# A change to a kernel

A Trainium2 kernel in raw Bass. Each change is traced through the code before it is run; then its result is given, and at the end why.

## The inputs

From the reference program:

~~~python
D_MODEL = 1024
BATCH = 1
SEQ = 512
DEPTH = 1
CHUNK = 64
N_META = 16
Q_BLOCK = 128
HEAD_DIM = 64
H_SB = 8
H_DIFF = 4
D_SB = H_SB * HEAD_DIM
D_DIFF = H_DIFF * 2 * HEAD_DIM
D_MIX = D_SB + D_DIFF
D_IN = 3 * D_SB + 3 * D_DIFF
N_BUCKETS = 32
MAX_DISTANCE = 128
N_EXPERTS = 32
TOP_K = 4
D_FF = D_MODEL
SWIGLU_ALPHA = 1.702
SWIGLU_LIMIT = 7.0
EXPERT_BLOCK = 128
NORM_EPS = 1e-6
SUBLN_EPS = 1e-5
NEG_BIG = -1e30
kernel_name = "hymba_stickbreak_diffattn_gptoss_moe"
_drawn_inputs = setup_inputs
def setup_inputs(seed: int = 0) -> dict:
    key = jax.random.key(seed)
    ks = jax.random.split(key, 20)
    f32 = jnp.float32
    nrm = lambda k, shape, s: jax.random.normal(k, shape, f32) * s
    return {
        "x": nrm(ks[0], (BATCH, SEQ, D_MODEL), 1.0),
        "meta_tokens": nrm(ks[1], (N_META, D_MODEL), 1.0),
        "rel_bias": nrm(ks[2], (N_BUCKETS, H_DIFF), 0.3),
        "attn_norm": 1.0 + nrm(ks[3], (DEPTH, D_MODEL), 0.02),
        "w_in": nrm(ks[4], (DEPTH, D_MODEL, D_IN), D_MODEL ** -0.5),
        "w_out": nrm(ks[5], (DEPTH, D_MIX, D_MODEL), D_MIX ** -0.5),
        "lambda_q1": nrm(ks[6], (DEPTH, HEAD_DIM), 0.1),
        "lambda_k1": nrm(ks[7], (DEPTH, HEAD_DIM), 0.1),
        "lambda_q2": nrm(ks[8], (DEPTH, HEAD_DIM), 0.1),
        "lambda_k2": nrm(ks[9], (DEPTH, HEAD_DIM), 0.1),
        "subln_gain": 1.0 + nrm(ks[10], (DEPTH, 2 * HEAD_DIM), 0.02),
        "ffn_norm": 1.0 + nrm(ks[11], (DEPTH, D_MODEL), 0.02),
        "w_router": nrm(ks[12], (DEPTH, D_MODEL, N_EXPERTS), D_MODEL ** -0.5),
        "b_router": nrm(ks[13], (DEPTH, N_EXPERTS), 0.01),
        "w1": nrm(ks[14], (DEPTH, N_EXPERTS, D_MODEL, 2 * D_FF), D_MODEL ** -0.5),
        "b1": nrm(ks[15], (DEPTH, N_EXPERTS, 2 * D_FF), 0.01),
        "w2": nrm(ks[16], (DEPTH, N_EXPERTS, D_FF, D_MODEL), D_FF ** -0.5),
        "b2": nrm(ks[17], (DEPTH, N_EXPERTS, D_MODEL), 0.01),
        "final_norm": 1.0 + nrm(ks[18], (D_MODEL,), 0.02),
    }
def setup_inputs(seed=0):
    import zlib
    import numpy as np
    out = dict(_drawn_inputs(seed))
    spreads = {}
    factors = {'lambda_k2': 4.229, 'b1': 8.0, 'b2': 8.0, 'final_norm': 2.905}
    for name, (base, spread) in spreads.items():
        noise = np.random.default_rng([zlib.crc32(name.encode()), seed]).standard_normal(out[name].shape)
        drawn = base * np.exp(spread * noise) if base else spread * noise
        out[name] = __import__('jax').numpy.asarray(drawn.astype(out[name].dtype))
    for name, factor in factors.items():
        out[name] = (out[name] * factor).astype(out[name].dtype)
    return out
~~~

## The kernel

This version passes the check below. Parts that the changes do not touch are left out, as marked.

~~~python
import numpy as np
import concourse.bass as bass
from concourse import mybir
from contextlib import ExitStack
F32 = mybir.dt.float32
BF16 = mybir.dt.bfloat16
I32 = mybir.dt.int32
U32 = mybir.dt.uint32
ACT = mybir.ActivationFunctionType
ALU = mybir.AluOpType
AX = mybir.AxisListType
P = 128
D = 1024
KT = D // P
T = 512
TT = T // P
META = 16
NKEY = META + T
HD = 64
HS, HF = 8, 4
NE, TOPK = 32, 4
SLOTS = 32
Q = P // SLOTS
QD = D // Q
THR = T // SLOTS
AHEAD = 64
MAXBLK = (T * TOPK + NE * (SLOTS - 1)) // SLOTS
# ... lines 28 to 36 stand in the diff
LAMBDA_INIT = 0.2
HID_LIMIT, HID_ALPHA = 7.0, 1.702
STRIDE = 17
C_ID, C_SLOT, C_EXP, C_D, C_B, C_R, C_CM, C_CA = 0, 128, 160, 161, 162, 163, 164, 165
# ... lines 41 to 44 left out
B_MASK, B_TRI, B_ONE, B_TOK = 0, 128, 256, 384
# ... lines 46 to 86 left out
        self.eng, self.sem, self.n = eng, sem, 0
# ... lines 88 to 91 left out
def build(nc, I, out):
    ctx = ExitStack()
    with ctx:
        def sb(name, shape, dt=F32):
            return ctx.enter_context(nc.sbuf_tensor("sb_" + name, shape, dt))
        def sem(name):
            return ctx.enter_context(nc.semaphore(name))
        btab = nc.dram_tensor("btab", [HF, P, NREL], F32, kind="Internal")
        xfd = nc.dram_tensor("xfd", [Q * T + P, QD], F32, kind="Internal").ap()
        acc = nc.dram_tensor("accd", [T + SLOTS, D], F32, kind="Internal").ap()
        def token_tile(table, t):
            return table[Q * P * t:Q * P * (t + 1), :].rearrange("(p c) n -> p (c n)", c=Q)
        arena = sb("arena", [P, 6 * CH])
        def slot(i):
            return arena[:, i * CH:(i + 1) * CH].rearrange("p (h k n) -> p h k n", h=2, k=KT)
        def w1t(par):
            return arena[:, 3 * par * CH:(3 * par + 2) * CH].rearrange("p (k n) -> p k n", k=KT)
# ... lines 109 to 123 stand in the diff
        ofs += 10 * P
        oflat = dif[:, ofs:ofs + HF * TT * P]
# ... lines 126 to 132 left out
        assert ofs <= CH
        fgain = arena[:, 0:D]
        fh = arena[:, D:5 * D].rearrange("p (t d) -> p t d", t=TT)
        fsq = arena[:, 5 * D:9 * D].rearrange("p (t d) -> p t d", t=TT)
        wo = slot(2)
        o = 3 * CH
        qs = arena[:, o:o + 4 * T].rearrange("p (f q) -> p f q", f=4)
# ... lines 140 to 146 stand in the diff
        o += KT * NKEY
        nT = arena[:, o:o + KT * NKEY].rearrange("p (k n) -> p k n", k=KT)
        mixT = arena[:, o:o + KT * T].rearrange("p (k n) -> p k n", k=KT)
        cstage = arena[:, o:o + NCB]
        o += KT * NKEY
        vreg = arena[:, o:o + 5 * D]
        v = vreg.rearrange("p (t d) -> p t d", t=5)
        o += 5 * D
        bias = arena[:, o:o + HF * NKEY].rearrange("p (h c) -> p h c", h=HF)
        bchunk = arena[0:NE, o:o + D]
        mid = arena[0:NE, o + D:o + D + D // 2].bitcast(BF16)
        o += HF * NKEY
# ... lines 159 to 175 left out
        def turned(o):
            return work[:, o:o + QD].rearrange("p (j n) -> p j n", j=2)
# ... lines 178 to 213 left out
        later1, strib, onesb = cb[:, B_MASK:B_MASK + P], cb[:, B_TRI:B_TRI + P], cb[:, B_ONE:B_ONE + P]
        ca = sb("ca", [P, NCA])
        ident = ca[:, C_ID:C_ID + P]
# ... lines 217 to 240 left out
        PS = ctx.enter_context(nc.psum_tensor("PS", [P, 8, 512], F32))
        PF = PS[:, :, :].rearrange("p b n -> p (b n)")
        ca_in, cb_in, gain_in, meta_in = sem("ca_in"), sem("cb_in"), sem("gain_in"), sem("meta_in")
        x_in = [sem(f"x_in{t}") for t in range(TT)]
        w_in_full = [sem(f"w_in_full{g}") for g in range(6)]
# ... lines 246 to 248 left out
        consts_ready, ss_done, xn_done = sem("consts_ready"), sem("ss_done"), sem("xn_done")
        rinv_ready, eps_ready = sem("rinv_ready"), sem("eps_ready")
        tr_done, nT_ready = sem("tr_done"), sem("nT_ready")
# ... lines 252 to 258 stand in the diff
        lam_exp = sem("lam_exp")
        lo_done = sem("lo_done")
        sc_done, sc_ready, p_ready, a_ready = sem("sc_done"), sem("sc_ready"), sem("p_ready"), sem("a_ready")
        aT_done, aTx_ready, aTm_ready, o_done = sem("aT_done"), sem("aTx_ready"), sem("aTm_ready"), sem("o_done")
# ... lines 263 to 280 left out
        w1_read, w2_read = sem("w1_read"), sem("w2_read")
        gat_ready, sig_ready, hid_step, act_ready = sem("gat_ready"), sem("sig_ready"), sem("hid_step"), sem("act_ready")
# ... lines 283 to 290 stand in the diff
            return I["w1"][e, c * QD:(c + 1) * QD, :].rearrange("(p j) n -> p j n", j=2)
# ... lines 292 to 296 left out
        def _(sp):
            sp.dma_start(mx, I["meta_tokens"]).then_inc(meta_in, 16)
            sp.dma_start(gain, I["attn_norm"].to_broadcast([P, D])).then_inc(gain_in, 16)
# ... lines 300 to 302 left out
            for j, n in enumerate(("lambda_q1", "lambda_k1", "lambda_q2", "lambda_k2")):
                sp.dma_start(lamv[:, j, :], I[n].to_broadcast([P, HD])).then_inc(lam_in, 16)
            for g in range(6):
                sp.dma_start(slot(g // 2)[:, g % 2], I["w_in"][:, g * 512:(g + 1) * 512]
                             .rearrange("(k p) n -> p k n", p=P)).then_inc(w_in_full[g], 16)
            sp.wait_ge(brow_ready, 2)
            sp.dma_start(btab.ap(), brow.unsqueeze(1).to_broadcast([HF, P, NREL])).then_inc(btab_out, 16)
            sp.wait_ge(btab_out, 16)
# ... lines 311 to 320 stand in the diff
            sp.dma_start(br, I["b_router"].to_broadcast([P, NE])).then_inc(rout_in, 16)
# ... lines 322 to 325 left out
            sp.dma_start(gain, I["ffn_norm"].to_broadcast([P, D])).then_inc(gain_in, 16)
# ... lines 327 to 332 stand in the diff
                sp.wait_ge(h_ready, 2 * (t + 1))
# ... lines 334 to 338 left out
            sp.dma_start(acc[T:T + SLOTS, :], h[0:SLOTS, 0, :]).then_inc(h_out, 16)
            sp.dma_start(xfd[Q * T:Q * T + P, :], stage[1][:, 0:QD]).then_inc(xf_out[TT - 1], 16)
# ... lines 341 to 367 left out
            sp.dma_start(fgain, I["final_norm"].to_broadcast([P, D])).then_inc(acc_in, 16)
# ... lines 369 to 376 left out
        def _(pool):
# ... lines 378 to 387 stand in the diff
                src = I["b1"][:, c * D:(c + 1) * D] if c < 2 else I["b2"]
                pool.dma_start(bchunk, src).then_inc(bch_in, 16)
                pool.wait_ge(bch_in, 16 * (c + 1))
                cols = slice(c * D, (c + 1) * D)
                step(nc.gpsimd.tensor_copy(low[:, cols], bchunk))
                step(nc.gpsimd.tensor_tensor(bchunk, bchunk, low[:, cols], ALU.subtract))
# ... lines 394 to 398 left out
            pool.wait_ge(ball_ready, 1)
# ... lines 400 to 411 stand in the diff
                pool.wait_ge(list_ready, n + 1)
# ... lines 413 to 450 left out
        def _(act):
            step = Steps(act, act_step)
            def rsqrt(src, y, n, eps):
                rows = slice(0, src.shape[0])
                step(nc.scalar.activation(y, src, ACT.Ln, scale=1.0 / n, bias=eps[rows]))
                act.activation(y, y, ACT.Exp, scale=-0.5).then_inc(rinv_ready, 1)
# ... lines 457 to 462 left out
            def nT_copy(i):
                act.wait_ge(tr_done, i + 1)
                s = 2 * (i % 4)
                rows = META if i == 0 else P
                c0 = 0 if i == 0 else META + (i - 1) * P
                act.activation(nT[:, :, c0:c0 + rows].rearrange("p (b k) n -> p b k n", b=2),
                               PS[:, s:s + 2, :].rearrange("p b (k n) -> p b k n", k=4)[:, :, :, 0:rows],
                               ACT.Copy).then_inc(nT_ready, 1)
            act.wait_ge(eps_ready, 3)
            for i in range(5):
                rows = META if i == 0 else P
# ... lines 474 to 476 left out
                act.activation(PS[0:rows, 2 * (i % 4):2 * (i % 4) + 2, :],
                               srcs[i].rearrange("p (b n) -> p b n", b=2), ACT.Square,
                               accum_out=ss[0:rows, i:i + 1]).then_inc(ss_done, 1)
            act.wait_ge(ss_done, 5)
# ... lines 481 to 539 stand in the diff
                for s in range(2):
                    sc = scb[i % 4][:, s, 0:w]
                    act.activation(sc, sc, ACT.Exp, scale=-1.0, bias=nmd[:, i % 4, s:s + 1],
                                   accum_out=rsd[:, i % 4, s:s + 1]).then_inc(p_ready, 1)
            def diff_copies(i):
                t = i % TT
                act.wait_ge(aT_done, i + 1)
                act.activation(aTb[i % 2][:, 0:t + 1, :],
                               PS[:, 4, 0:(t + 1) * P].rearrange("p (b q) -> p b q", q=P),
                               ACT.Copy).then_inc(aTx_ready, 1)
            def diff_squares(i):
# ... lines 551 to 573 left out
            for t in range(TT):
# ... lines 575 to 579 left out
                act.activation(stT[t % 2].rearrange("p (b k) n -> p b k n", b=2),
                               PS[:, 4:6, :].rearrange("p b (k n) -> p b k n", k=4),
                               ACT.Copy).then_inc(xfT_ready, 1)
# ... lines 583 to 591 left out
            def sigmoid(n, b):
                act.wait_ge(gat_ready, n + 1)
                act.activation(PS[:, 2 + b, 0:QD], gat[b], ACT.Sigmoid, scale=HID_ALPHA).then_inc(sig_ready, 1)
# ... lines 595 to 621 left out
        def _(dve):
# ... lines 623 to 627 left out
            def rsqrt(src, y, n, eps, ready, count):
                rows = slice(0, src.shape[0])
                dve.wait_ge(ready, count)
# ... lines 631 to 634 left out
            def rsqrt_units(src, y, nx, ny, n, eps, ready, count):
                dve.wait_ge(ready, count)
# ... lines 637 to 644 left out
            nc.vector.tensor_copy(identb, ident).then_inc(consts_ready, 1)
# ... lines 646 to 648 left out
            for i in range(5):
                rows = META if i == 0 else P
# ... lines 651 to 654 left out
                nc.vector.scalar_tensor_tensor(stage[i % 2][0:rows, :], srcs[i], rinv[0:rows, i:i + 1],
                                               gain[0:rows, :], ALU.mult, ALU.mult).then_inc(xn_done, 1)
# ... lines 657 to 661 left out
            for j in range(2):
# ... lines 663 to 683 stand in the diff
                        for c in range(3):
                            step(nc.vector.tensor_copy(v[0:META, 4, c0 + c * P:c0 + (c + 1) * P],
                                                       PS[c * 32:c * 32 + META, b, 0:P]))
                        nc.vector.tensor_copy(v[0:META, 4, c0 + 3 * P:c0 + 4 * P],
# ... lines 688 to 709 stand in the diff
                lo = w - P * TT if w > 512 else 0
# ... lines 711 to 715 left out
                bt = bias[:, hh, NKEY - w:NKEY]
                n = 2 * (i % 2)
                if lo:
                    for s in range(2):
                        nc.vector.tensor_tensor_reduce(
                            scb[c][:, s, 0:lo], PS[:, 5, s * META:(s + 1) * META], bt[:, 0:lo], 1.0, FAR,
# ... lines 722 to 729 left out
            def difference(i):
                w = META + P * (i % TT + 1)
# ... lines 732 to 737 left out
                nc.vector.scalar_tensor_tensor(p0, p1, rid[:, c, 2:3], p0, ALU.mult, ALU.add)\
# ... lines 739 to 761 stand in the diff
                if i + 1 < HF * TT:
# ... lines 763 to 767 left out
            rsqrt_units(ssd, rinvd, nxd, nyd, 2 * HD, 1e-5, rinv_ready, 2)
            dve.wait_ge(o_kept, HF * TT)
            for hh in range(HF):
                o4 = oall[:, hh * TT:(hh + 1) * TT, :]
                nc.vector.tensor_tensor(
                    o4, o4, rinvd[:, hh * TT:(hh + 1) * TT].unsqueeze(2).to_broadcast([P, TT, P]),
# ... lines 774 to 832 left out
            nc.vector.tensor_scalar(keyd, ident[0:NE, 0:NE], code, None, ALU.mult).then_inc(code_ready, 1)
# ... lines 834 to 842 left out
            nc.vector.tensor_scalar(keyd, ident[0:NE, 0:NE], place, None, ALU.mult).then_inc(place_ready, 1)
# ... lines 844 to 907 left out
            def outputs(n, b):
                dve.wait_ge(y_done, n + 1)
                dve.wait_ge(added, n + 1)
                for c in range(Q):
                    rows = slice(c * SLOTS, (c + 1) * SLOTS)
                    nc.vector.tensor_scalar(yb[b][:, c * QD:(c + 1) * QD], PS[rows, 4, 0:QD],
                                            gates[rows, bass.ds(n, 1)], None, ALU.mult).then_inc(y_ready, 1)
# ... lines 915 to 953 left out
        def _(pe):
            mm = nc.tensor.matmul
            pe.wait_ge(consts_ready, 2)
            for i in range(5):
                rows = META if i == 0 else P
                pe.wait_ge(xn_done, i + 1)
                if i >= 4:
                    pe.wait_ge(nT_ready, i - 3)
                for k in range(KT):
                    last = nc.tensor.transpose(PS[:, 2 * (i % 4) + k // 4, (k % 4) * P:(k % 4) * P + rows],
                                               stage[i % 2][0:rows, k * P:(k + 1) * P], ident[0:rows, 0:rows])
                last.then_inc(tr_done, 1)
            pe.wait_ge(hot_in, 32)
            pe.wait_ge(nT_ready, 5)
            for b in range(2):
# ... lines 969 to 986 stand in the diff
                    elif g in (1, 4):
                        n = NKEY // 2
                        mm(PS[:, b, 0:n], w[:, k, f * P:(f + 1) * P], nT[:, k, 0:n], **io)
                        last = mm(PS[:, b + 1, 0:n], w[:, k, f * P:(f + 1) * P], nT[:, k, n:NKEY], **io)
                    elif f < 4:
                        last = mm(PS[:, b, :], nT[:, k, META + f * P:META + (f + 1) * P], w[:, k, :], **io)
                    else:
# ... lines 994 to 1059 stand in the diff
                    rows = slice(s * HD, (s + 1) * HD)
                    qh = qd[rows, hh, t * P:(t + 1) * P]
                    if lo:
                        if s == 1:
                            pe.wait_ge(lo_done, 2 * hh + 1)
                        mm(PS[:, 5, s * META:(s + 1) * META], qh, kT[rows, 4 + hh, 0:lo],
                           start=True, stop=True).then_inc(lo_done, 1)
                    last = mm(PS[:, b0 + s, 0:w - lo], qh, kT[rows, 4 + hh, lo:w], start=True, stop=True)
                    if s == 0:
                        last.then_inc(sc_done, 1)
                last.then_inc(sc_done, 1)
            def diff_values(i):
# ... lines 1072 to 1078 stand in the diff
                for b in range(t + 1):
                    nc.tensor.transpose(PS[:, 4, b * P:(b + 1) * P],
                                        a[:, META + b * P:META + (b + 1) * P], ident)
                nc.tensor.transpose(PS[0:META, 6 + i % 2, 0:P], a[:, 0:META], ident)\
                    .then_inc(aT_done, 1)
            def diff_product(i):
                hh, t = i // TT, i % TT
                pe.wait_ge(aTx_ready, i + 1)
                pe.wait_ge(aTm_ready, i + 1)
                for j, b in enumerate([*range(t + 1), 4]):
# ... lines 1089 to 1109 stand in the diff
                if i + 3 < HF * TT:
                    diff_scores(i + 3)
                diff_product(i)
            def out_part(u, k0, k1):
                t, n = u // 2, u % 2
                for k in range(k0, k1):
                    last = mm(PS[:, u % 4, :], mixT[:, k, t * P:(t + 1) * P], wo[:, n, k, :],
                              start=k == 0, stop=k == KT - 1)
                return last
            def out_tile(t):
                for u in (2 * t, 2 * t + 1):
                    if u >= 4:
# ... lines 1122 to 1127 stand in the diff
            for hh in range(HF):
                pe.wait_ge(on_ready, hh + 1)
                for t in range(TT):
                    last = nc.tensor.transpose(PS[:, 4 + hh, t * P:(t + 1) * P], oall[:, hh * TT + t, :], ident)
                last.then_inc(oT_done, 1)
            pe.wait_ge(diff_ready, HF)
            def turn_tokens(t):
# ... lines 1135 to 1137 left out
                for k in range(KT):
# ... lines 1139 to 1168 left out
            mm(PS[0:NE, 7, 0:NE], onesf, keyd, start=True, stop=True).then_inc(codes_done, 1)
            pe.wait_ge(place_ready, 1)
            mm(PS[0:NE, 7, 0:NE], onesf, keyd, start=True, stop=True).then_inc(places_done, 1)
            pe.wait_ge(nb_ready, 1)
            mm(PS[0:NE, 7, 0:2], later, nb2, start=True, stop=True).then_inc(bs_done, 1)
# ... lines 1174 to 1178 left out
            mm(PS[0:1, 4, NE:2 * NE], ee[:, 0:1], at, start=True, stop=True).then_inc(tab_done, 1)
# ... lines 1180 to 1289 left out
~~~

## The check

Each version is built for the chip and then run in the instruction-level simulator with its race detector on. The run must end, and the outputs must be finite and agree with the reference within bounds. A version can fail by a data race, a semaphore race, a deadlock, NaN or inf, wrong values, a read of memory that it has not written, or a refusal by the build. The simulator fills memory that was never written with NaN and refuses most reads of bytes that still belong to an earlier tile.

## Change 1, to the kernel above

~~~diff
--- before.py
+++ after.py
@@ -28,9 +28,10 @@
 NG = MAXBLK + 7
 CH = 8192
 WID = [META + P * (t + 1) for t in range(TT)]
-OFF = [sum(WID[t + 1:]) for t in range(TT)]
 ZW = sum(WID)
-WTW = 5 * 512
+HALVES = ((3, 0), (2, 1))
+HW = ZW // 2
+ROUNDS = HS
 REL0 = NKEY - 1
 NREL = 656
 NEG, FAR = -1e30, 3e38
@@ -109,15 +110,14 @@
         def w2t(par):
             return arena[:, (3 * par + 2) * CH:(3 * par + 3) * CH].rearrange("p (k n) -> p k n", k=KT)
         stick = arena[:, 0:CH]
-        ub = [stick[:, i * ZW:(i + 1) * ZW] for i in range(2)]
-        sgb = [stick[:, (2 + i) * ZW:(3 + i) * ZW] for i in range(3)]
-        pref = stick[:, 5 * ZW:6 * ZW + 1]
+        ub, pref = stick[:, 0:ZW], stick[:, ZW:2 * ZW + 1]
+        sgb = [stick[:, 2 * ZW + 4 + i * ZW:2 * ZW + 4 + (i + 1) * ZW] for i in range(2)]
+        o = 4 * ZW + 4
+        wTx, wTd, wTm = (stick[:, o + a * P:o + b * P].rearrange("p (b q) -> p b q", q=P)
+                         for a, b in ((0, 6), (6, 10), (10, 14)))
+        assert o + 14 * P <= CH
         dif = arena[:, CH:2 * CH]
         scb = [dif[:, 2 * i * NKEY:2 * (i + 1) * NKEY].rearrange("p (s n) -> p s n", s=2) for i in range(4)]
-        wTb = [arena[:, 2 * CH + i * WTW:2 * CH + (i + 1) * WTW] for i in range(2)]
-        wTx = [x[:, 0:4 * T].rearrange("p (b q) -> p b q", b=TT) for x in wTb]
-        wTd = [x.rearrange("p (b q) -> p b q", b=TT) for x in wTb]
-        wTm = [x[:, 4 * T:5 * T] for x in wTb]
         ofs = 8 * NKEY
         aTb = [dif[:, ofs + i * 5 * P:ofs + (i + 1) * 5 * P].rearrange("p (b q) -> p b q", b=5)
                for i in range(2)]
@@ -140,7 +140,8 @@
         o += 4 * T
         qd = arena[:, o:o + 4 * T].rearrange("p (f q) -> p f q", f=4)
         o += 4 * T
-        zmask = arena[:, o:o + ZW]
+        zmask = [arena[:, o + i * ZW:o + (i + 1) * ZW] for i in range(2)]
+        assert o + 2 * ZW <= 4 * CH
         o = 4 * CH
         h = arena[:, o:o + TT * D].rearrange("p (t d) -> p t d", t=TT)
         kT = arena[:, o:o + KT * NKEY].rearrange("p (f n) -> p f n", f=KT)
@@ -252,7 +253,7 @@
         brow_mm, brow_ready, ball_ready = sem("brow_mm"), sem("brow_ready"), sem("ball_ready")
         zeros_ready, masked = sem("zeros_ready"), sem("masked")
         proj_done, q_ready, kv_ready = sem("proj_done"), sem("q_ready"), sem("kv_ready")
-        z_done = [sem("z_done0"), sem("z_done1")]
+        z_done, zlo_done, mix_kept = sem("z_done"), sem("zlo_done"), sem("mix_kept")
         u_ready, sg_ready, scan_done, w_ready = sem("u_ready"), sem("sg_ready"), sem("scan_done"), sem("w_ready")
         tp_done, wa_ready, wd_ready = sem("tp_done"), sem("wa_ready"), sem("wd_ready")
         pv_done, stick_ready = sem("pv_done"), sem("stick_ready")
@@ -283,8 +284,22 @@
         actT_done, actT_ready, y_ready, y_out = sem("actT_done"), sem("actT_ready"), sem("y_ready"), sem("y_out")
         acc_in, fin_sq, fin_ready, out_out = sem("acc_in"), sem("fin_sq"), sem("fin_ready"), sem("out_out")
         fin_sq_odd = sem("fin_sq_odd")
-        units = [(g, i) for g in range(6) for i in range(5 if g in (2, 5) else 4)]
+        units = [(g, i) for g in range(3) for i in range(5 if g == 2 else 4)]
+        units += [(g, i) for i in range(4) for g in (3, 4, 5)] + [(5, 4)]
         is_q = [g in (0, 3) for g, _ in units]
+        EARLY = 8
+        banks = [(2 * (u % 4), 2 * (u % 4) + 1) if g == 1 else (2 * (u % 4),)
+                 for u, (g, _) in enumerate(units[:EARLY])]
+        banks += [(3,), (4,), (5,), (3,), (4,)]
+        banks += [(5,), (3, 4), (5,), (3,), (4, 5), (3,)] * 2 + [(4,)]
+        PSTEPS = KT * (len(units) - EARLY)
+        def evicted(u):
+            return sum(is_q[:u + 1]) if is_q[u] else u + 1 - sum(is_q[:u + 1])
+        def before_in_banks(u):
+            return max((x for x in range(u) if set(banks[x]) & set(banks[u])), default=None)
+        def place_of(r, j):
+            return min(28 + (5 * (6 * r + j) + 1) // 2, PSTEPS)
+        FIRST_SCORES = 20
         MT = (1, 2, 3, 4)
         block = ctx.enter_context(nc.Block())
         def w1v(e, c):
@@ -311,10 +326,11 @@
             sp.wait_ge(ball_ready, 1)
             sp.dma_start(bias, bass.AP(btab, REL0 - META - (T - P), [[NREL - 1, P], [P * NREL, HF], [1, NKEY]]))\
                 .then_inc(bias_in, 16)
-            sp.wait_ge(stick_ready, HS // 2)
+            sp.wait_ge(proj_done, len(units))
             for n in range(2):
                 sp.dma_start(wo[:, n], I["w_out"][:, n * 512:(n + 1) * 512]
                              .rearrange("(k p) n -> p k n", p=P)).then_inc(wo_full, 16)
+            sp.wait_ge(stick_ready, ROUNDS)
             for c in range(2):
                 sp.dma_start(w1t(0)[:, 2 * c:2 * c + 2, :], w1v(0, c)).then_inc(w1_full[0][c], 16)
             sp.dma_start(wr, I["w_router"].rearrange("(k p) e -> p k e", p=P)).then_inc(rout_in, 16)
@@ -327,6 +343,7 @@
             sp.wait_ge(oT_done, HF)
             for c in range(2, 4):
                 sp.dma_start(w1t(0)[:, 2 * c:2 * c + 2, :], w1v(0, c)).then_inc(w1_full[0][c], 16)
+            sp.wait_ge(mix_kept, 1)
             for c in range(2):
                 sp.dma_start(w1t(1)[:, 2 * c:2 * c + 2, :], w1v(1, c)).then_inc(w1_full[1][c], 16)
             for t in range(TT):
@@ -378,10 +395,12 @@
             step = Steps(pool, pool_step)
             pool.dma_start(cstage, I["cb"]).then_inc(cb_in, 16)
             zero = Steps(pool, zeros_ready)
-            zero(nc.gpsimd.memset(zmask, 0.0))
+            zero(nc.gpsimd.memset(arena[:, 3 * CH + 8 * T:3 * CH + 8 * T + 2 * ZW], 0.0))
             pool.wait_ge(consts_ready, 2)
-            for t in range(TT):
-                zero(nc.gpsimd.tensor_copy(zmask[:, OFF[t] + WID[t] - P:OFF[t] + WID[t]], later1))
+            for half, tiles in enumerate(HALVES):
+                for s in range(2):
+                    for end in (WID[tiles[0]], HW):
+                        zero(nc.gpsimd.tensor_copy(zmask[half][:, s * HW + end - P:s * HW + end], later1))
             step(nc.gpsimd.memset(ball[:, :], 0.0))
             low = ball[0:NE, :]
             for c in range(3):
@@ -400,12 +419,13 @@
             pool.wait_ge(bias_in, 16)
             nc.gpsimd.memset(bias[0:HD, :, NKEY - HD:NKEY], -NEG).then_inc(masked, 1)
             pool.wait_ge(masked, 1)
-            pool.wait_ge(proj_done, sum(g < 4 for g, _ in units))
+            pool.wait_ge(proj_done, EARLY)
+            zero(nc.gpsimd.memset(wTm, 0.0))
+            pool.wait_ge(proj_done, len(units))
             for i in range(2):
                 zero(nc.gpsimd.memset(aTb[i][:, 4, :], 0.0))
-            pool.wait_ge(proj_done, len(units))
-            for i in range(2):
-                zero(nc.gpsimd.memset(wTm[i], 0.0))
+            pool.wait_ge(stick_ready, ROUNDS)
+            nc.gpsimd.tensor_copy(mixT[:, 0:4, :], qs).then_inc(mix_kept, 1)
             def gather(n, b):
                 if not (isinstance(n, int) and n == 0):
                     pool.wait_ge(gather_turn, n)
@@ -481,59 +501,66 @@
             rsqrt(ss, rinv, D, eps6)
             for i in range(5):
                 nT_copy(i)
-            for u, (g, f) in enumerate(units):
-                if not is_q[u]:
-                    continue
-                act.wait_ge(proj_done, u + 1)
-                b = 2 * (u % 4)
-                if g == 0:
-                    act.activation(qs[:, f, :], PS[:, b, :], ACT.Copy).then_inc(q_ready, 2)
-                    continue
-                act.activation(qd[:, f, :], PS[:, b, :], ACT.Copy, scale=-(HD ** -0.5)).then_inc(q_ready, 2)
+            def query_copies(u0, u1):
+                for u in range(u0, u1):
+                    if not is_q[u]:
+                        continue
+                    g, f = units[u]
+                    act.wait_ge(proj_done, u + 1)
+                    if g == 0:
+                        act.activation(qs[:, f, :], PS[:, banks[u][0], :], ACT.Copy).then_inc(q_ready, 1)
+                    else:
+                        act.activation(qd[:, f, :], PS[:, banks[u][0], :], ACT.Copy, scale=-(HD ** -0.5))\
+                            .then_inc(q_ready, 1)
+            query_copies(0, EARLY)
             act.wait_ge(lam_exp, 1)
             act.activation(lsum, lsum, ACT.Exp).then_inc(lam_exp, 1)
-            def stick_gates(hh):
-                z = PF[:, 3 * (hh % 2) * 512:3 * (hh % 2) * 512 + ZW]
-                act.wait_ge(z_done[hh % 2], hh // 2 + 1)
-                if hh >= 2:
-                    act.wait_ge(scan_done, hh - 1)
-                act.activation(ub[hh % 2], z, ACT.Sigmoid, scale=-(HD ** -0.5)).then_inc(u_ready, 1)
-                if hh >= 3:
-                    act.wait_ge(tp_done, 4 * (hh - 2))
-                act.activation(sgb[hh % 3], z, ACT.Sigmoid, scale=HD ** -0.5).then_inc(sg_ready, 1)
-            def stick_copies(hh):
-                w = wTd[hh % 2]
-                turned = PS[:, 6, :].rearrange("p (b q) -> p b q", b=TT)
-                act.wait_ge(tp_done, 4 * hh + 1)
-                if hh == 0:
-                    act.wait_ge(zeros_ready, 9)
-                act.activation(w[:, 0:3, P:2 * P], turned[:, 0:3, :], ACT.Copy).then_inc(wa_ready, 1)
-                act.activation(w[:, 0, 3 * P:4 * P], turned[:, 3, :], ACT.Copy).then_inc(wa_ready, 1)
-                act.wait_ge(tp_done, 4 * hh + 2)
-                act.activation(wTm[hh % 2][0:META, :], PS[0:META, 7, :], ACT.Copy).then_inc(wa_ready, 1)
-                act.wait_ge(tp_done, 4 * hh + 3)
-                act.activation(w[:, 0:2, 2 * P:3 * P], turned[:, 0:2, :], ACT.Copy).then_inc(wa_ready, 1)
-            def stick_out(f):
-                act.wait_ge(pv_done, f + 1)
-                act.activation(mixT[:, f, :], PS[:, 6, :], ACT.Copy).then_inc(stick_ready, 1)
+            def stick_gates(r, out, scale, ready):
+                out2 = out.rearrange("p (s n) -> p s n", s=2)
+                act.activation(out2[:, :, 0:512], PS[:, 0:2, :], ACT.Sigmoid, scale=scale).then_inc(ready, 1)
+                act.activation(out2[:, :, 512:HW], PS[:, 2, 0:2 * (HW - 512)].rearrange("p (s n) -> p s n", s=2),
+                               ACT.Sigmoid, scale=scale).then_inc(ready, 1)
+            def stick_stay(r):
+                act.wait_ge(z_done, 2 * r + 2)
+                if r >= 1:
+                    act.wait_ge(scan_done, r)
+                stick_gates(r, ub, -(HD ** -0.5), u_ready)
+            def stick_take(r):
+                if r >= 2:
+                    act.wait_ge(tp_done, 4 * (r - 1))
+                stick_gates(r, sgb[r % 2], HD ** -0.5, sg_ready)
+            def turned(n):
+                return PS[:, 6 + n % 2, :].rearrange("p (b q) -> p b q", q=P)
+            done = EARLY
             act.preload_act_table(ACT.Sigmoid)
-            stick_gates(0)
-            stick_gates(1)
-            stick_copies(0)
-            stick_gates(2)
-            stick_copies(1)
-            stick_gates(3)
-            for f in range(2, HS // 2):
-                stick_gates(2 * f)
-                stick_out(f - 2)
-                stick_copies(2 * f - 2)
-                stick_gates(2 * f + 1)
-                stick_copies(2 * f - 1)
-            stick_out(HS // 2 - 2)
-            act.preload_act_table_set("natural_log_exp_and_others")
-            stick_copies(HS - 2)
-            stick_copies(HS - 1)
-            stick_out(HS // 2 - 1)
+            stick_stay(0)
+            stick_take(0)
+            for r in range(ROUNDS):
+                upto = EARLY + place_of(r, 0) // KT
+                query_copies(done, upto)
+                done = upto
+                if r + 1 < ROUNDS:
+                    stick_stay(r + 1)
+                act.wait_ge(tp_done, 4 * r + 1)
+                act.activation(wTx[:, 0:4, :], turned(5 * r), ACT.Copy).then_inc(wa_ready, 1)
+                if r + 1 < ROUNDS:
+                    stick_take(r + 1)
+                else:
+                    act.preload_act_table_set("natural_log_exp_and_others")
+                act.wait_ge(tp_done, 4 * r + 2)
+                act.activation(wTx[:, 4:6, :], turned(5 * r + 1)[:, 0:2, :], ACT.Copy).then_inc(wa_ready, 1)
+                upto = EARLY + place_of(r, 3) // KT
+                query_copies(done, upto)
+                done = upto
+                act.wait_ge(tp_done, 4 * r + 4)
+                if r == 0:
+                    act.wait_ge(zeros_ready, 10)
+                act.activation(wTm[0:META, :, :], turned(5 * r + 3)[0:META, :, :], ACT.Copy).then_inc(wa_ready, 1)
+                act.wait_ge(pv_done, r + 1)
+                low, high = sorted(HALVES[r % 2])
+                act.activation(qs[:, r // 2, :].rearrange("p (t q) -> p t q", q=P)[:, low:high + 1:high - low, :],
+                               turned(5 * r + 4)[:, 0:2, :], ACT.Copy).then_inc(stick_ready, 1)
+            query_copies(done, len(units))
             def diff_exp(i):
                 w = META + P * (i % TT + 1)
                 act.wait_ge(sc_ready, 2 * i + 2)
@@ -663,21 +690,18 @@
                 step(nc.vector.tensor_tensor(lamv[:, 2 * j, :], lamv[:, 2 * j, :], lamv[:, 2 * j + 1, :], ALU.mult))
                 step(nc.vector.reduce_sum(lsum[:, j:j + 1], lamv[:, 2 * j, :], AX.X))
             nc.vector.tensor_scalar(gcol, gcol, 1.0 - LAMBDA_INIT, None, ALU.mult).then_inc(lam_exp, 1)
-            first = True
-            for u, (g, f) in enumerate(units):
-                if is_q[u]:
-                    continue
-                dve.wait_ge(proj_done, u + 1)
-                if first:
-                    dve.wait_ge(nT_ready, 5)
-                    dve.wait_ge(xn_done, 5)
-                    first = False
-                b = 2 * (u % 4)
-                if g in (1, 4):
-                    ft = f + (0 if g == 1 else 4)
-                    nc.vector.tensor_copy(kT[:, ft, :].rearrange("p (b n) -> p b n", b=2),
-                                          PS[:, b:b + 2, 0:NKEY // 2]).then_inc(kv_ready, 1)
-                else:
+            def kept_copies(u0, u1):
+                for u in range(u0, u1):
+                    if is_q[u]:
+                        continue
+                    g, f = units[u]
+                    dve.wait_ge(proj_done, u + 1)
+                    b = banks[u][0]
+                    if g in (1, 4):
+                        ft = f + (0 if g == 1 else 4)
+                        nc.vector.tensor_copy(kT[:, ft, :].rearrange("p (b n) -> p b n", b=2),
+                                              PS[:, b:b + 2, 0:NKEY // 2]).then_inc(kv_ready, 1)
+                        continue
                     c0 = 0 if g == 2 else 512
                     if f == 4:
                         step(nc.vector.memset(v[:, 4, c0:c0 + 512], 0.0))
@@ -688,22 +712,38 @@
                                               PS[96:96 + META, b, 0:P]).then_inc(kv_ready, 1)
                     else:
                         nc.vector.tensor_copy(v[:, f, c0:c0 + 512], PS[:, b, :]).then_inc(kv_ready, 1)
+            dve.wait_ge(nT_ready, 5)
+            dve.wait_ge(xn_done, 5)
+            done = EARLY + FIRST_SCORES // KT
+            kept_copies(0, done)
             dve.wait_ge(lam_exp, 2)
             step(nc.vector.tensor_tensor(nlam, lsum[:, 1:2], lsum[:, 0:1], ALU.subtract))
             step(nc.vector.tensor_scalar(nlam, nlam, -LAMBDA_INIT, None, ALU.add))
-            def stick_weights(hh):
-                dve.wait_ge(u_ready, hh + 1)
-                if hh >= 1:
-                    dve.wait_ge(w_ready, hh)
-                nc.vector.tensor_tensor_scan(pref[:, 0:ZW][:, ::-1], ub[hh % 2][:, ::-1], zmask[:, ::-1], 1.0,
+            def stick_weights(r):
+                dve.wait_ge(u_ready, 2 * r + 2)
+                if r >= 1:
+                    dve.wait_ge(w_ready, r)
+                nc.vector.tensor_tensor_scan(pref[:, 0:ZW][:, ::-1], ub[:, ::-1], zmask[r % 2][:, ::-1], 1.0,
                                              ALU.mult, ALU.max).then_inc(scan_done, 1)
-                dve.wait_ge(scan_done, hh + 1)
-                dve.wait_ge(sg_ready, hh + 1)
-                nc.vector.tensor_tensor(sgb[hh % 3], sgb[hh % 3], pref[:, 1:ZW + 1], ALU.mult).then_inc(w_ready, 1)
-            def stick_own(hh):
-                dve.wait_ge(tp_done, 4 * hh + 4)
-                nc.vector.tensor_tensor(wTd[hh % 2][:, :, 0:P], PS[:, 7, :].rearrange("p (b q) -> p b q", b=TT),
-                                        strib.unsqueeze(1).to_broadcast([P, TT, P]), ALU.mult).then_inc(wd_ready, 1)
+                dve.wait_ge(scan_done, r + 1)
+                dve.wait_ge(sg_ready, 2 * r + 2)
+                nc.vector.tensor_tensor(sgb[r % 2], sgb[r % 2], pref[:, 1:ZW + 1], ALU.mult).then_inc(w_ready, 1)
+            step(nc.vector.memset(pref[:, ZW:ZW + 1], 1.0))
+            dve.wait_ge(zeros_ready, 9)
+            stick_weights(0)
+            for r in range(ROUNDS):
+                upto = EARLY + place_of(r, 0) // KT
+                kept_copies(done, upto)
+                done = upto
+                if r + 1 < ROUNDS:
+                    stick_weights(r + 1)
+                upto = EARLY + place_of(r, 2) // KT
+                kept_copies(done, upto)
+                done = upto
+                dve.wait_ge(tp_done, 4 * r + 3)
+                nc.vector.tensor_tensor(wTd, PS[:, 6 + r % 2, :].rearrange("p (b q) -> p b q", q=P),
+                                        strib.unsqueeze(1).to_broadcast([P, 4, P]), ALU.mult).then_inc(wd_ready, 1)
+            kept_copies(done, len(units))
             def scores(i):
                 hh, t, c = i // TT, i % TT, i % 4
                 w = META + P * (t + 1)
@@ -739,23 +779,16 @@
                     .then_inc(a_ready, 1)
             def meta_copy(i):
                 dve.wait_ge(aT_done, i + 1)
+                if i == 0:
+                    dve.wait_ge(zeros_ready, 12)
                 nc.vector.tensor_copy(aTb[i % 2][0:META, 4, :], PS[0:META, 6 + i % 2, 0:P])\
                     .then_inc(aTm_ready, 1)
             def keep(i):
                 dve.wait_ge(o_done, i + 1)
                 nc.vector.tensor_scalar(oall[:, i, :], PS[:, 6 + i % 2, 0:P], rid[:, i % 4, 0:1], None, ALU.mult)\
                     .then_inc(o_kept, 1)
-            step(nc.vector.memset(pref[:, ZW:ZW + 1], 1.0))
-            dve.wait_ge(zeros_ready, 5)
-            stick_weights(0)
-            for hh in range(HS - 2):
-                stick_weights(hh + 1)
-                stick_own(hh)
-            stick_weights(HS - 1)
             scores(0)
-            stick_own(HS - 2)
             scores(1)
-            stick_own(HS - 1)
             difference(0)
             scores(2)
             for i in range(HF * TT):
@@ -969,18 +1002,21 @@
                 mm(PS[0:HF, b, 0:328], rs[0:NE, 0:HF], hot[:, b * 328:(b + 1) * 328],
                    start=True, stop=True).then_inc(brow_mm, 1)
             pe.wait_ge(brow_ready, 2)
-            for u, (g, f) in enumerate(units):
-                if u >= 4:
-                    nq, nkv = sum(is_q[:u - 3]), u - 3 - sum(is_q[:u - 3])
-                    if is_q[u - 4]:
-                        pe.wait_ge(q_ready, 2 * nq)
-                    else:
-                        pe.wait_ge(kv_ready, nkv)
-                if f == 0:
-                    pe.wait_ge(w_in_full[g], 16)
-                b = 2 * (u % 4)
-                w = slot(g // 2)[:, g % 2]
-                for k in range(KT):
+            def project(k0, k1):
+                for i in range(k0, k1):
+                    u, k = i // KT, i % KT
+                    g, f = units[u]
+                    if k == 0:
+                        x = before_in_banks(u)
+                        if x is not None:
+                            pe.wait_ge(q_ready if is_q[x] else kv_ready, evicted(x))
+                        if u == EARLY:
+                            for x in (EARLY - 2, EARLY - 1):
+                                pe.wait_ge(q_ready if is_q[x] else kv_ready, evicted(x))
+                        if f == 0:
+                            pe.wait_ge(w_in_full[g], 16)
+                    b = banks[u][0]
+                    w = slot(g // 2)[:, g % 2]
                     io = dict(start=k == 0, stop=k == KT - 1)
                     if g in (0, 3):
                         last = mm(PS[:, b, :], w[:, k, f * P:(f + 1) * P], nT[:, k, META:NKEY], **io)
@@ -994,66 +1030,110 @@
                         for c in range(4):
                             last = mm(PS[c * 32:c * 32 + META, b, 0:P], nT[:, k, 0:META],
                                       w[:, k, c * P:(c + 1) * P], **io)
-                last.then_inc(proj_done, 1)
-            pieces = [(t, c, min(c + 512 - c % 512, OFF[t] + WID[t])) for t in reversed(range(TT))
-                      for c in sorted({OFF[t], *(x for x in (512, 1024) if OFF[t] < x < OFF[t] + WID[t])})]
-            def stick_scores(f):
-                if f >= 1:
-                    pe.wait_ge(sg_ready, 2 * f)
-                for t, c0, c1 in pieces:
-                    for s in range(2):
-                        rows = slice(s * HD, (s + 1) * HD)
-                        last = mm(PF[:, 3 * s * 512 + c0:3 * s * 512 + c1], qs[rows, f, t * P:(t + 1) * P],
-                                  kT[rows, f, c0 - OFF[t]:c1 - OFF[t]], start=True, stop=True, skip_group_check=True)
-                        if (t, c1) == (0, ZW):
-                            last.then_inc(z_done[s], 1)
-            def stick_turn(hh):
-                w = sgb[hh % 3]
-                def turn(bank, i, t, b):
-                    c = OFF[t] + META + b * P
-                    return nc.tensor.transpose(PS[:, bank, i * P:(i + 1) * P], w[:, c:c + P], ident)
-                pe.wait_ge(w_ready, hh + 1)
-                if hh >= 1:
-                    pe.wait_ge(wa_ready, 4 * hh)
-                if hh >= 2 and hh % 2 == 0:
-                    pe.wait_ge(stick_ready, hh // 2)
-                for i, (t, b) in enumerate(((1, 0), (2, 1), (3, 2), (3, 0))):
-                    last = turn(6, i, t, b)
+                    if k == KT - 1:
+                        last.then_inc(proj_done, 1)
+            def stick_scores(r):
+                f, tiles = r // 2, HALVES[r % 2]
+                low, split = [], WID[tiles[0]]
+                for t, c0, c1 in ((tiles[0], 0, split), (tiles[1], split, HW)):
+                    low += [(t, c0, x, max(x, c0), min(y, c1)) for x, y in ((0, 512), (512, HW)) if c0 < y and x < c1]
+                def part(s, high, sem=None):
+                    rows = slice(s * HD, (s + 1) * HD)
+                    for t, c0, x, a, b in low:
+                        if (x > 0) == high:
+                            o = (HW - 512) * s + a - 512 if high else a
+                            last = mm(PS[:, 2 if high else s, o:o + b - a], qs[rows, f, t * P:(t + 1) * P],
+                                      kT[rows, f, a - c0:b - c0], start=True, stop=True, skip_group_check=True)
+                    return last
+                if r >= 1:
+                    pe.wait_ge(sg_ready, 2 * r)
+                part(0, True).then_inc(zlo_done, 1)
+                part(1, False)
+                part(0, False).then_inc(z_done, 1)
+                pe.wait_ge(zlo_done, r + 1)
+                part(1, True).then_inc(z_done, 1)
+            def crossed(r):
+                tiles = HALVES[r % 2]
+                return [(t, b) for t in tiles for b in range(t)]
+            def column(r, s, t):
+                tiles = HALVES[r % 2]
+                return s * HW + (0 if t == tiles[0] else WID[tiles[0]])
+            def turn(r, n, i, c, width):
+                return nc.tensor.transpose(PS[0:width, 6 + n % 2, i * P:(i + 1) * P], sgb[r % 2][:, c:c + width], ident)
+            def turn_first(r):
+                pe.wait_ge(w_ready, r + 1)
+                if r >= 1:
+                    pe.wait_ge(wa_ready, 3 * r)
+                for i, (s, (t, b)) in enumerate([(0, x) for x in crossed(r)] + [(1, crossed(r)[0])]):
+                    last = turn(r, 5 * r, i, column(r, s, t) + META + b * P, P)
                 last.then_inc(tp_done, 1)
-                if hh >= 1:
-                    pe.wait_ge(wd_ready, hh)
-                for t in range(TT):
-                    last = nc.tensor.transpose(PS[0:META, 7, t * P:(t + 1) * P], w[:, OFF[t]:OFF[t] + META], ident)
+            def turn_second(r):
+                if r >= 1:
+                    pe.wait_ge(stick_ready, r)
+                for i, (t, b) in enumerate(crossed(r)[1:]):
+                    last = turn(r, 5 * r + 1, i, column(r, 1, t) + META + b * P, P)
                 last.then_inc(tp_done, 1)
-                pe.wait_ge(wa_ready, 4 * hh + 2)
-                for i, (t, b) in enumerate(((2, 0), (3, 1))):
-                    last = turn(6, i, t, b)
+            def turn_own(r):
+                pe.wait_ge(wa_ready, 3 * r + 1)
+                for i in range(4):
+                    t = HALVES[r % 2][i % 2]
+                    last = turn(r, 5 * r + 2, i, column(r, i // 2, t) + META + t * P, P)
                 last.then_inc(tp_done, 1)
-                pe.wait_ge(wa_ready, 4 * hh + 3)
-                for t in range(TT):
-                    last = turn(7, t, t, t)
+            def turn_meta(r):
+                pe.wait_ge(wa_ready, 3 * r + 2)
+                for i in range(4):
+                    last = turn(r, 5 * r + 3, i, column(r, i // 2, HALVES[r % 2][i % 2]), META)
                 last.then_inc(tp_done, 1)
-            def stick_values(f):
-                pe.wait_ge(wa_ready, 8 * f + 8)
-                pe.wait_ge(wd_ready, 2 * f + 2)
-                for a in range(TT):
-                    for s in range(2):
-                        hh = 2 * f + s
-                        mm(PS[s * HD:(s + 1) * HD, 6, a * P:T], v[:, a, hh * HD:(hh + 1) * HD], wTx[s][:, a, a * P:T],
-                           start=a == 0, stop=False, skip_group_check=True)
-                for s in range(2):
-                    hh = 2 * f + s
-                    last = mm(PS[s * HD:(s + 1) * HD, 6, :], v[:, 4, hh * HD:(hh + 1) * HD], wTm[s],
-                              start=False, stop=True, skip_group_check=True)
+            def stick_values(r):
+                pe.wait_ge(wd_ready, r + 1)
+                pe.wait_ge(wa_ready, 3 * r + 3)
+                if r == 0:
+                    pe.wait_ge(kv_ready, evicted(units.index((2, 4))))
+                f, tiles = r // 2, HALVES[r % 2]
+                ring = 6 + (5 * r + 4) % 2
+                for i, t in enumerate(tiles):
+                    col = P * sorted(tiles).index(t)
+                    for b in range(t + 2):
+                        for s in range(2):
+                            hh = 2 * f + s
+                            if b < t:
+                                w = wTx[:, 3 * s + crossed(r).index((t, b)), :]
+                            else:
+                                w = wTd[:, 2 * s + i, :] if b == t else wTm[:, 2 * s + i, :]
+                            last = mm(PS[s * HD:(s + 1) * HD, ring, col:col + P],
+                                      v[:, min(b, 4) if b <= t else 4, hh * HD:(hh + 1) * HD], w,
+                                      start=i == 0 and b == 0, stop=b == t + 1, skip_group_check=True)
                 last.then_inc(pv_done, 1)
+            pos = KT * EARLY + FIRST_SCORES
+            project(0, pos)
+            pe.wait_ge(kv_ready, 4)
+            stick_scores(0)
+            for r in range(ROUNDS):
+                for j in range(6):
+                    to = KT * EARLY + place_of(r, j)
+                    project(pos, to)
+                    pos = to
+                    if j == 0 and r + 1 < ROUNDS:
+                        stick_scores(r + 1)
+                    if j == 1:
+                        turn_first(r)
+                    if j == 2:
+                        turn_second(r)
+                    if j == 3:
+                        turn_own(r)
+                    if j == 4:
+                        turn_meta(r)
+                    if j == 5:
+                        stick_values(r)
+            project(pos, KT * len(units))
             pe.wait_ge(kv_ready, sum(not q for q in is_q))
-            pe.wait_ge(q_ready, 2 * sum(is_q))
+            pe.wait_ge(q_ready, sum(is_q))
             def diff_scores(i):
                 hh, t, b0 = i // TT, i % TT, 2 * (i % 2)
                 w = META + P * (t + 1)
                 lo = w - P * TT if w > 512 else 0
                 if i < 2:
-                    pe.wait_ge(sg_ready, HS)
+                    pe.wait_ge(sg_ready, 2 * ROUNDS)
                 else:
                     pe.wait_ge(sc_ready, 2 * i - 2)
                 for s in range(2):
@@ -1072,7 +1152,7 @@
                 t = i % TT
                 pe.wait_ge(a_ready, i + 1)
                 if i < 2:
-                    pe.wait_ge(stick_ready, HS // 2)
+                    pe.wait_ge(stick_ready, ROUNDS)
                 else:
                     pe.wait_ge(o_kept, i - 1)
                 a = scb[i % 4][:, 0, :]
@@ -1089,21 +1169,8 @@
                     last = mm(PS[:, 6 + i % 2, 0:P], aTb[i % 2][:, b, :],
                               v[:, b, 512 + hh * P:512 + (hh + 1) * P], start=j == 0, stop=b == 4)
                 last.then_inc(o_done, 1)
-            stick_scores(0)
-            stick_scores(1)
-            stick_turn(0)
-            stick_turn(1)
-            for f in range(2, HS // 2):
-                stick_scores(f)
-                stick_values(f - 2)
-                stick_turn(2 * f - 2)
-                stick_turn(2 * f - 1)
-            stick_values(HS // 2 - 2)
             diff_scores(0)
             diff_scores(1)
-            stick_turn(HS - 2)
-            stick_turn(HS - 1)
-            stick_values(HS // 2 - 1)
             diff_scores(2)
             for i in range(HF * TT):
                 diff_values(i)
@@ -1122,6 +1189,7 @@
                         pe.wait_ge(h_ready, u - 3)
                     out_part(u, 4 if u < 4 else 0, KT).then_inc(op_done, 1)
             pe.wait_ge(wo_full, 32)
+            pe.wait_ge(mix_kept, 1)
             pe.wait_ge(sc_ready, 2 * HF * TT)
             for u in range(4):
                 out_part(u, 0, 4)
~~~

### Trace

1. The hunks in order.
 - Constants: `OFF`, `WTW` go; `HALVES`, `HW`=672, `ROUNDS`=8 come.
 - Arena: `ub`, `pref`, two `sgb`, `wTx/wTd/wTm` all in `stick`; `zmask` doubles.
 - Semaphores: one `z_done`, plus `zlo_done`, `mix_kept`.
 - `units` reordered, `banks`, `evicted`, `before_in_banks`, `place_of`.
 - SP: `wo` waits on `proj_done`; w1 loads wait on `stick_ready`, `mix_kept`.
 - Pool: new masks, `wTm` memset, copy of `qs` to `mixT`.
 - ACT, DVE and PE: heads go by rounds of two heads and two query tiles, interleaved with projections.
 - `meta_copy`, `diff_scores`, `diff_values`, `out_part`: new wait values.

2. Space. `WID`=[144,272,400,528], `ZW`=1344; 528+144 and 400+272 both give 672. `ub` 0..1344, `pref` to 2689, `sgb` 2692..5380, weights to 5380+1792=7172, within 8192. `zmask` ends at 3·CH+4096+2688, inside 4·CH. Both asserts hold.

3. Are slot 0's weights (groups 0 and 1) still read when `stick` is written? Units 0..7 are exactly those groups. `ub` is written after `z_done` 2, from matmuls issued after 84 projection steps; the Trainium skill says matmuls complete in program order. DVE's `pref` memset follows `kept_copies(0, 10)`, hence `proj_done` 10. Pool's `wTm` memset waits `proj_done` 8. Slot 1 (`dif`) is touched only after all 26 units, and `wo` waits `proj_done` 26. Closed.

4. Projection banks. Early: 0,2,4,6, then (0,1),(2,3),(4,5),(6,7). Later units use only 3,4,5. `before_in_banks` takes only the latest sharer; can a two-bank unit miss the other one? u14 (3,4): u11 and u12, both kept units, copied in order by DVE. u17 (4,5): u14, u15. u20: u17, u18. u23: u20, u21. All kept units, so the larger count covers both. Query sharers: u15 after u13, u18 after u16, u21 after u19, u24 after u22, each waiting `q_ready`. u25 waits u23. u8 also waits for u6 and u7. `stick_scores(0)` waits `kv_ready` 4, which frees banks 0..2 and 6,7; `q_ready` was already 4 before u7. Closed.

5. Scores. Even round, tile 3: columns 0..512 and 512..528; tile 0: 528..672. Odd round: tile 2 gives 0..400; tile 1 gives 400..512 and 512..672. Low pieces go to bank s; high pieces to bank 2 at 160·s. Every column that `stick_gates` reads is written. Bank 2 receives two row tiles (partitions 0..63 and 64..127), which the Trainium skill's PSUM page forbids at the same time. `part(0, True).then_inc(zlo_done, 1)` and `pe.wait_ge(zlo_done, r + 1)` separate them. The next round waits `sg_ready` 2r, both reads of every gate. Closed.

6. Ring of banks 6,7, n=5r..5r+4. Each use must follow the evacuation of n-2. First: `wa_ready` 3r covers the previous meta copy. Second: `stick_ready` r covers the previous values. Own: `wa_ready` 3r+1. Meta: 3r+2. Values: `wd_ready` r+1. DVE reads bank `6 + r % 2`, equal to the parity of 5r+2. Closed.

7. Single buffers. `wTx` and `wTm` are rewritten by ACT after `pv_done` of the previous round. `wTd` is rewritten after `tp_done` 4r+3, and that transpose follows `stick_values(r-1)` on PE. `ub` waits `scan_done` r; `pref` waits `w_ready` r; `sgb[r%2]` waits `tp_done` 4(r-1), all turns of r-2. Closed.

8. Accumulation in `stick_values`. Only i=0, b=0 has `start`, for each s. Tile i=1 goes to other columns without it. Does it add stale data? The Trainium skill says `first_mm` clears bits over the whole bank in the written quadrants, so the second tile's first matmul overwrites. The s halves lie in different quadrants, so neither clears the other. Indices: t=3 gives b=0..2 crossed, 3 diagonal, 4 meta; t=0 gives diagonal, meta. `crossed(r)` has three entries in both parities; 3·s+index matches the 4+2 turning split. Right values.

9. Do the projections deadlock with the rounds? `place_of`: r=0 gives 28,31,33,36,38,41; r=1 gives 43,46,48,51,53,56. Unit u12 ends at step 40, before `stick_values(0)`, which waits `kv_ready` 9. DVE copies u12 in r=1 before `stick_weights(2)`, needing only `tp_done` 3 first, which `turn_own(0)` has given. Middle: u17 starts at step 72 and waits u15, which ended at 64; DVE takes it at r=3's first slot (73), after `tp_done` 11 from `turn_own(2)` at 66. Queries: u13 ends at 48, ACT takes it at (1,3), place 51, needing `turn_second(1)` at 48; u15 starts at 56. End: u25 starts at 136 and waits u23, taken at (7,0), place 133; the cap of 144 is met at (7,5). Tightest distance is 8 steps against slots about 10 apart, and the events a slot needs always precede it. No cycle.

10. Round dependencies. `stick_weights(r+1)` on DVE needs `stick_take(r+1)`, which needs ACT's copy after `turn_first(r)`, which needs `w_ready` r+1 from the iteration before. `turn_own(r)` needs only `wa_ready` 3r+1. No loop.

11. `zeros_ready`: 1+8=9, then `wTm` 10, `aTb` 12. The waits 9, 10, 12 agree, assuming `Steps` (left out) counts as the old 5 and 9 imply. The new masks fill the last 128 columns of each of the four segments; the scan covers them reversed, with `pref[ZW]` set once.

12. `qs` as output. Round r writes tiles `low:high+1:high-low`: 0 and 3, or 1 and 2. Those query tiles were last read by `stick_scores(r)`; the odd round reads the other two, and its scores precede `pv_done` of the even one. Pool copies `qs` to `mixT` after `stick_ready` 8 and all 26 projections, so `nT` in the same bytes is dead. PE waits `mix_kept` before `out_part`; SP waits it before loading w1 over `qs`. GpSimd touches SBUF only, which is legal. Closed.

13. Later stages. `diff_scores` waits `sg_ready` 16 and all `kv_ready`, freeing banks 0..3 and 5; `diff_values` waits `stick_ready` 8. `meta_copy` waits 12. Consistent.

14. Nothing found fails. The riskiest new accesses are the bank 2 writes from two row tiles, closed by `pe.wait_ge(zlo_done, r + 1)`, and the reuse of `qs`, closed by `pv_done`. Omitted lines leave some doubt; the forecast is a pass.

Verdict before the run: it passes the check (chance of passing: 83 in 100).

### Result

The version passed the check. It also gave the right result on a Trainium2 chip.

## Why change 1 passed

A near version failed with a data race:

~~~text
RaceCondition: Single-core race (core 0)
WRITE(sb_arena) without proper synchronization with prior op WRITE(sb_arena) which is Pool instruction #41, but this WRITE is only synchronized with Pool instructions through #40.
Prior Instruction I-383 :  PL Memset wait:S[proj_done]>=26 out=[dt.float32@sb_arena_set+12928:[[49152, 128], [1, 128]]] mode=Const constant=0  update:S[zeros_ready]++1
Current Instruction I-1174 : DVE TensorCopy wait:S[aT_done]>=1 out=[dt.float32@sb_arena_set+12928:[[49152, 16], [1, 128]]] in=[dt.float32@PS_set+3072:[[4096, 16], [1, 128]]]  update:S[aTm_ready]++1
~~~

From that version to this one:

~~~diff
--- before.py
+++ after.py
@@ -572,6 +572,4 @@
                 t = i % TT
                 act.wait_ge(aT_done, i + 1)
-                if i == 0:
-                    act.wait_ge(zeros_ready, 12)
                 act.activation(aTb[i % 2][:, 0:t + 1, :],
                                PS[:, 4, 0:(t + 1) * P].rearrange("p (b q) -> p b q", q=P),
@@ -782,4 +780,6 @@
             def meta_copy(i):
                 dve.wait_ge(aT_done, i + 1)
+                if i == 0:
+                    dve.wait_ge(zeros_ready, 12)
                 nc.vector.tensor_copy(aTb[i % 2][0:META, 4, :], PS[0:META, 6 + i % 2, 0:P])\
                     .then_inc(aTm_ready, 1)
~~~

The place where the near version broke is the fifth block of `aTb`. Pool zeroes `aTb[i][:, 4, :]` as `zeros_ready` increments 11 and 12, and DVE's `meta_copy` then writes rows `0:META` of those bytes.

In the old kernel all nine zeroing steps were covered by ACT's `act.wait_ge(zeros_ready, 9)` before its first `wa_ready`. PE's turns and `tp_done` carried that on to DVE through `stick_own`. After the change ACT waits only for 10, which ends at `wTm`; the two `aTb` memsets come after it.

The near version put the wait for 12 in ACT's `diff_copies`. That function writes `aTb[i % 2][:, 0:t + 1, :]`, at most blocks 0 to 3, so the wait guarded none of ACT's own writes; through `aTx_ready` it ordered PE's later read of block 4, not DVE's first write to it. DVE waited only on `aT_done`, a PE semaphore.

The message names the pair: memset I-383 and DVE copy I-1174, both at 12928, which is 8192+4224+512, block 4 of `aTb[0]`. DVE was synchronized through Pool #40, likely the `wTm` memset, while the memset is #41.

The rule, from the message and the code, is that the later writer must itself be ordered behind the earlier one. `dve.wait_ge(zeros_ready, 12)` does that. The other version's chip run is not run.

The trace in hindsight. The forecast was right. Steps 11 and 13 touched the deciding place, but only as counts: "The waits 9, 10, 12 agree" and "`meta_copy` waits 12". Neither paired Pool's memset with DVE's write to the same block, nor noted that the wait for 10 no longer covers `aTb`; the count of 12 would agree on ACT too.

No step's conclusion is false. Step 9's "slots about 10 apart" is loose: by `place_of`, DVE's slots are 5 and 10 steps apart and ACT's 7 or 8. Recounted: 672 per half, 26 units, 144 steps, the printed places, the bank sharers, the ring of banks 6 and 7, and 9, 10 and 12 zeroing steps.

Step 11 rested on the left-out body of `Steps`; the pass settles that its counts work, along with step 9's schedule.

To carry over. When one semaphore's waits are split because its producers move later, list for each wait the bytes its engine then writes, and check that the engine overwriting the zeroed block is the one ordered behind the memset.
